# A change to a kernel

A Trainium2 kernel in Tile for eight cores. Each change is traced through the code before it is run; then its result is given, and at the end why.

## The inputs

From the reference program:

~~~python
D_MODEL = 1024
BATCH = 1
SEQ = 256
DEPTH = 2
CHUNK = 64
N_MIXERS = 2
CONV_WIDTH = 31
HGRN_EXPAND = 128
HGRN_HEADS = D_MODEL // HGRN_EXPAND
HEAD_K = HGRN_EXPAND
HEAD_V = D_MODEL // HGRN_HEADS
FFN_DIM = 2816
N_EXPERTS = 8
TOP_K = 2
EXPERT_DIM = 3584
N_EVEN = (DEPTH + 1) // 2
N_ODD = DEPTH // 2
EPS = 1e-6
kernel_name = "hybrid_conformer_hgrn2_moe_trunk"
_drawn_inputs = setup_float32
def setup_float32(seed: int = 0) -> dict:
    key = jax.random.key(0)
    ks = jax.random.split(key, 24)
    d, f32 = D_MODEL, jnp.float32
    def nrm(k, shape, fan_in, scale=1.0):
        return jax.random.normal(k, shape, f32) * (scale * fan_in ** -0.5)
    def gain(k, shape):
        return 1.0 + 0.05 * jax.random.normal(k, shape, f32)
    def bias(k, shape):
        return 0.02 * jax.random.normal(k, shape, f32)
    return {
        "x": jax.random.normal(ks[0], (BATCH, SEQ, d), f32),
        "norm_g": gain(ks[1], (DEPTH, 4, d)),
        "conv_w_in": nrm(ks[2], (N_EVEN, d, 2 * d), d),
        "conv_b_in": bias(ks[3], (N_EVEN, 2 * d)),
        "conv_dw_w": nrm(ks[4], (N_EVEN, CONV_WIDTH, d), CONV_WIDTH),
        "conv_dw_b": bias(ks[5], (N_EVEN, d)),
        "conv_ln_g": gain(ks[6], (N_EVEN, d)),
        "conv_ln_b": bias(ks[7], (N_EVEN, d)),
        "conv_w_out": nrm(ks[8], (N_EVEN, d, d), d),
        "conv_b_out": bias(ks[9], (N_EVEN, d)),
        "hgrn_w_in": nrm(ks[10], (N_ODD, d, 4 * d), d),
        "hgrn_lower_bounds": 0.5 * jax.random.normal(ks[11], (DEPTH, d), f32),
        "hgrn_norm_g": gain(ks[12], (N_ODD, HEAD_V)),
        "hgrn_w_out": nrm(ks[13], (N_ODD, d, d), d),
        "ffn_w_gu": nrm(ks[14], (N_EVEN, d, 2 * FFN_DIM), d),
        "ffn_w_down": nrm(ks[15], (N_EVEN, FFN_DIM, d), FFN_DIM),
        "moe_router": nrm(ks[16], (N_ODD, d, N_EXPERTS), d),
        "moe_w_gu": nrm(ks[17], (N_ODD, N_EXPERTS, d, 2 * EXPERT_DIM), d),
        "moe_w_down": nrm(ks[18], (N_ODD, N_EXPERTS, EXPERT_DIM, d), EXPERT_DIM),
    }
def setup_float32(seed=0):
    import zlib
    import numpy as np
    out = dict(_drawn_inputs(seed))
    spreads = {}
    factors = {}
    for name, (base, spread) in spreads.items():
        noise = np.random.default_rng([zlib.crc32(name.encode()), seed]).standard_normal(out[name].shape)
        drawn = base * np.exp(spread * noise) if base else spread * noise
        out[name] = __import__('jax').numpy.asarray(drawn.astype(out[name].dtype))
    for name, factor in factors.items():
        out[name] = (out[name] * factor).astype(out[name].dtype)
    return out
def setup_inputs():
    return {k: jnp.asarray(v).astype(jnp.bfloat16) for k, v in setup_float32(0).items()}
~~~

## The kernel

This version passes the check below. Parts that the changes do not touch are left out, as marked.

~~~python
import numpy as np
import concourse.bass as bass
from concourse import mybir
ALL = ("core_a", "core_b", "hbm")
BF = mybir.dt.bfloat16
FH = mybir.dt.float16
F32 = mybir.dt.float32
AF = mybir.ActivationFunctionType
OP = mybir.AluOpType
LNEXP = "natural_log_exp_and_others"
SILU = "silu_and_others"
GROUPS = [list(range(8))]
EPS = 1e-6
TAPS = [w for i in range(13) for w in ((i, 18 + i) if i < 13 else ())] + list(range(13, 18))
T = 256
TL = 32
C = 256
def input_shard_spec():
    return {
        "conv_dw_w": (None, None, ALL),
        "conv_dw_b": (None, ALL),
        "hgrn_lower_bounds": (None, ALL),
        "hgrn_w_out": (None, ALL, None),
        "ffn_w_down": (None, ALL, None),
        "moe_w_gu": (None, ALL, None, None),
        "moe_w_down": (None, ALL, None, None),
    }
def decay_sums():
    a, t = np.arange(128)[:, None], np.arange(128)[None, :]
    out = np.zeros((128, 10, 128), np.float32)
    def halves(L):
        mid = t // (2 * L) * (2 * L) + L
        return (a >= mid) & (a <= t), (a < mid) & (a > t)
# ... lines 34 to 42 left out
    return out.astype(np.float16)
def _raw(inst):
    return getattr(inst, "ins", inst)
def kernel(tc, ins, outs):
    nc = tc.nc
    V, S, G, PE, SP = nc.vector, nc.scalar, nc.gpsimd, nc.tensor, nc.sync
    def gate(dma, inst):
        a, b = _raw(dma), _raw(inst)
        tc.add_manual_dep(a, b.name, mybir.DependencyInfo(mybir.DependencyClass.Sync, mybir.DependencyReason.DATA), reason="pace the weight loads")
    def paced(inst, loads):
        for o, a in loads:
            gate(SP.dma_start(out=o, in_=a), inst)
    def bcast(dst, src, kind, pattern):
        with tc.collective(replica_groups=GROUPS, shared_outs=[dst], sems=1) as cc:
            (r,) = cc.sems
            inc = cc.remote_dma_broadcast_einops(dst, src, remote_sem=r, **{kind: pattern})
            cc.wait_inc(r, inc, acquire=[dst])
            return cc.last_trigger
    pid = SP.partition_id()
# ... lines 62 to 66 left out
    ):
        def ps(shape, dt=F32):
            return psp.tile(shape, dt, name="ps", tag="ps")
        identb = per.tile([128, 128], BF, name="identb")
        identh = per.tile([128, 128], FH, name="identh")
        identf = per.tile([128, 128], F32, name="identf")
        onesm = per.tile([128, 128], BF, name="onesm")
        ones1 = per.tile([128, 128], BF, name="ones1")
        onesh = per.tile([128, 128], BF, name="onesh")
        epst = per.tile([128, 1], F32, name="epst")
        iota_c = per.tile([128, C], F32, name="iota_c")
        triu = per.tile([128, 128], BF, name="triu")
# ... lines 79 to 84 left out
        pj = pjp.tile([128, 128], F32, name="pj")
        def fill(n):
            for _ in range(n):
                PE.matmul(pj[:], onesm[:], onesm[:], start=True, stop=True)
        vec = per.tile([128, 128], F32, name="vec")
        hT = per.tile([128, 8, TL], F32, name="hT")
        eid = per.tile([128, 1], F32, name="eid")
        etab = nc.inline_tensor(np.arange(8, dtype=np.float32).reshape(8, 1), name="etab")
        ctab = nc.inline_tensor(decay_sums(), name="ctab")
        def gcol(l, n):
            c = (l * 4 + n) * 8
            return vec[:, c:c + 8].unsqueeze(2).to_broadcast([128, 8, TL])
        def rstd(out, mean_sq, n):
            tmp = (per.tile([128, TL], F32, name="rtmp", tag="rtmp") if n <= TL else big_tmp)
            S.activation(out=tmp[:, 0:n], in_=mean_sq, func=AF.Ln, bias=epst[:])
            return S.activation(out=out, in_=tmp[:, 0:n], func=AF.Exp, scale=-0.5)
        def v3(c):
            return vecb[:, c:c + 8].unsqueeze(2).to_broadcast([128, 8, TL])
        def tok(t, k, j=None):
            a = t[:, k] if j is None else t[:, k, 4 * j:4 * j + 4]
            return a.rearrange("p r t -> p (r t)")
        def flat(ap):
            return ap.rearrange("p a b -> p (a b)")
        gsrc = ins["moe_w_gu"][0, 0].rearrange("(m p) f -> p m f", p=128)
        dsrc = ins["moe_w_down"][0, 0].rearrange("(m p) f -> p m f", p=128)
        def gu_halves(tiles, j):
            return [(t[:, :, h * 512:(h + 1) * 512], gsrc[:, :, h * 3584 + i * 512:h * 3584 + (i + 1) * 512])
                    for i, t in ((j, tiles[j]),) for h in range(2)]
        wgu = [per.tile([128, 8, 1024], BF, name=f"wgu{j}") for j in range(4)]
        first = [l for j in range(4) for l in gu_halves(wgu, j)]
        with tc.sbuf_pool(name="early", bufs=1) as ea:
            wfg = ea.tile([128, 8, 704], BF, name="wfg")
            wfd = ea.tile([128, 3, 1024], BF, name="wfd")
            whi = ea.tile([128, 8, 512], BF, name="whi")
            who = ea.tile([128, 1024], BF, name="who")
            sg = ea.tile([128, T], F32, name="sg")
            hid = ea.tile([128, 3, T], FH, name="hid")
            fs, ee, l1, le, l2, qs, es, sq_, qq, so, os_, og, ro, big_tmp, eq0 = [ea.tile([128, T], F32, name=n) for n in ("fs", "ee", "l1", "le", "l2", "qs", "es", "sg_", "qq", "so", "os", "og", "ro", "bt", "eq0")]
            qd, kd, osq = [ea.tile([128, T], BF, name=n) for n in ("qd", "kd", "osq")]
            gl, lk = [ea.tile([128, 2, 128], FH, name=n) for n in ("gl", "lk")]
            ex = [ea.tile([128, 2, T], FH, name=f"ex{i}") for i in range(2)]
            vv = ea.tile([128, 2, 128], FH, name="vv")
            at = ea.tile([128, 3, 128], FH, name="at")
            on = ea.tile([128, T], FH, name="on")
            qls = {L: ea.tile([128, T // (2 * L), L], FH, name=f"ql{L}") for L in (16, 32, 64, 128)}
            cons = ea.tile([128, 10, 128], FH, name="cons")
            lbrow = ea.tile([128, 128], F32, name="lbrow")
            one = ea.tile([128, 1], F32, name="one")
            lbf = ea.tile([128, 128], F32, name="lbf")
            conv_pool = tc.sbuf_pool(name="conv", bufs=1, side="right")
            cv = conv_pool.__enter__()
            wout = cv.tile([128, 8, 1024], BF, name="wout")
            xt = cv.tile([128, 2, 1024], BF, name="xt")
            rows = cv.tile([128, 128], BF, name="rows")
            xo = cv.tile([TL, 1024], BF, name="xo")
            win = cv.tile([128, 8, 256], BF, name="win")
            diag = cv.tile([128, 31, 128], BF, name="diag")
            rowb = cv.tile([32, 128], BF, name="rowb")
            brow = cv.tile([1, 1024], BF, name="brow")
            V.memset(at[:, 0:2, :], 0.0)
            cmask = ea.tile([128, 128], F32, name="cmask")
            V.memset(rows[96:128, :], 0.0)
            V.memset(rowb[:], 0.0)
            for j in range(2):
                SP.dma_start(out=xt[:, j, :], in_=ins["x"][0, j * 128:(j + 1) * 128, :])
            S.dma_start(out=rows[0:64, :], in_=ins["norm_g"][:].rearrange("l n (m p) -> (l n m) p", p=128))
            S.dma_start(out=rows[64:95, :], in_=ins["conv_dw_w"][0])
            S.dma_start(out=rows[95:96, :], in_=ins["conv_dw_b"][:])
            SP.dma_start(out=rows[96:98, :], in_=ins["conv_b_in"][:].rearrange("o (h c) -> (o h) c", h=2)[:, bass.ds(pid * 128, 128)])
            S.preload_act_table_set(LNEXP)
            for h in (1, 0):
                SP.dma_start(out=win[:, :, h * 128:(h + 1) * 128],
                             in_=ins["conv_w_in"][0].rearrange("(m p) c -> p m c", p=128)[:, :, bass.ds(pid * 128 + h * 1024, 128)])
            SP.dma_start(out=rowb[0:8, :], in_=ins["conv_ln_g"][0].rearrange("(m p) -> m p", p=128))
            SP.dma_start(out=rowb[8:16, :], in_=ins["conv_ln_b"][0].rearrange("(m p) -> m p", p=128))
            SP.dma_start(out=rowb[16:18, :], in_=ins["hgrn_lower_bounds"][:])
            SP.dma_start(out=rowb[18:19, :], in_=ins["hgrn_norm_g"][:])
            SP.dma_start(out=xo[:], in_=ins["x"][0, bass.ds(pid * TL, TL), :])
            SP.dma_start(out=wout[:], in_=ins["conv_w_out"][0].rearrange("(m p) c -> p m c", p=128))
            SP.dma_start(out=brow[:], in_=ins["conv_b_out"][:])
            SP.dma_start(out=eid[:], in_=etab[bass.ds(pid, 1), :].to_broadcast([128, 1]))
            wr = per.tile([128, 8, 8], BF, name="wr")
            SP.dma_start(out=wr[:], in_=ins["moe_router"][0].rearrange("(m p) e -> p m e", p=128))
            SP.dma_start(out=cons[:], in_=ctab[:, :, :])
            ms = cv.tile([128, 2], F32, name="ms")
            rs = cv.tile([128, 2], F32, name="rs")
            junk = cv.tile([128, 1024], BF, name="junk")
            junk2 = cv.tile([128, 1024], BF, name="junk2")
            V.tensor_copy(out=identb[:], in_=identf[:])
            V.tensor_copy(out=identh[:], in_=identf[:])
            fill(22)
            tps = [ps([128, 4, T], BF) for _ in range(2)]
            for j in range(2):
# ... lines 178 to 180 left out
            PE.transpose(pv[:], rows[:], identb[:])
            S.activation(out=junk[:], in_=xt[:, 0, :], func=AF.Square, scale=1.0 / 32.0, accum_out=ms[:, 0:1])
            V.scalar_tensor_tensor(out=junk2[:], in0=xt[:, 1, :], scalar=1.0 / 1024.0, in1=xt[:, 1, :], op0=OP.mult, op1=OP.mult, accum_out=ms[:, 1:2])
            V.tensor_copy(out=vec[:], in_=pv[:])
            xnT = cv.tile([128, 8, T], FH, name="xnT")
            for m in range(0, 8, 2):
                V.tensor_scalar(out=xnT[:, m, :], in0=tps[0][:, m // 2, :], scalar1=vec[:, m:m + 1], scalar2=None, op0=OP.mult)
            for m in range(1, 8, 2):
                S.activation(out=xnT[:, m, :], in_=tps[1][:, m // 2, :], func=AF.Copy, scale=vec[:, m:m + 1])
            rstd(rs[:], ms[:], 2)
            S.preload_act_table_set(SILU)
            rl = cv.tile([128, 2, 128], F32, name="rl")
            rall0 = cv.tile([128, T], F32, name="rall0")
            for j in range(2):
                V.tensor_copy(out=rl[:, j, :], in_=rs[:, j:j + 1].to_broadcast([128, 128]))
            sm = per.tile([128, 8], F32, name="sm")
            vecb = cv.tile([128, 32], F32, name="vecb")
            def tap(e, w):
                e.tensor_scalar(out=diag[:, w, :], in0=identb[:], scalar1=vec[:, 64 + w:65 + w], scalar2=0.5, op0=OP.mult, op1=OP.mult)
            V.tensor_scalar(out=sm[:, 0:1], in0=vec[:, 97:98], scalar1=0.5, scalar2=None, op0=OP.mult)
# ... lines 201 to 214 left out
            th = cv.tile([128, T], F32, name="th")
            av = cv.tile([128, T], F32, name="av")
            upad = cv.tile([128, 30 + T], FH, name="upad")
# ... lines 218 to 229 left out
            V.tensor_tensor(out=sm[:, 1:2], in0=vecb[:, 17:18], in1=vecb[:, 16:17], op=OP.subtract)
            S.activation(out=sm[:, 2:3], in_=sm[:, 1:2], func=AF.Tanh, scale=0.5)
            S.preload_act_table_set(LNEXP)
            V.tensor_scalar(out=sm[:, 3:4], in0=sm[:, 2:3], scalar1=0.5, scalar2=0.5, op0=OP.mult, op1=OP.add)
            V.tensor_scalar(out=sm[:, 4:5], in0=sm[:, 2:3], scalar1=-0.5, scalar2=0.5, op0=OP.mult, op1=OP.add)
# ... lines 235 to 239 left out
            plb = ps([128, 128])
            PE.matmul(plb[:], lbf[:], identf[:], start=True, stop=True)
            S.copy(out=lbrow[:], in_=plb[:])
            yc = cv.tile([128, T], FH, name="yc")
            e0 = V.tensor_scalar(out=yc[:], in0=pc[:], scalar1=vec[:, 95:96], scalar2=None, op0=OP.add)
            paced(e0, [(wfg[:, :, h * 352:(h + 1) * 352], ins["ffn_w_gu"][0].rearrange("(m p) c -> p m c", p=128)[:, :, bass.ds(pid * 352 + h * 2816, 352)]) for h in range(2)]
                  + [(wfd[:, 0:2, :], ins["ffn_w_down"][0, 0:256, :].rearrange("(m p) c -> p m c", p=128)), (wfd[0:96, 2, :], ins["ffn_w_down"][0, 256:352, :])])
            ya = per.tile([128, 8, TL], FH, name="ya")
            bcast(ya[:], yc[:], "rearrange", "R p (S t) -> S p R t")
            G.iota(iota_c[:], pattern=[[1, C]], base=0, channel_multiplier=0, allow_small_or_imprecise_dtypes=True)
            G.memset(triu[:], 1.0)
            G.affine_select(out=triu[:], in_=triu[:], pattern=[[1, 128]], compare_op=OP.is_gt, fill=0.0, base=0, channel_multiplier=-1)
            G.memset(cmask[:], 1.0)
            G.affine_select(out=cmask[:], in_=cmask[:], pattern=[[1, 128]], compare_op=OP.is_ge, fill=0.0, base=0, channel_multiplier=-1)
            px = ps([128, 8, TL], BF)
            for m in range(8):
                PE.transpose(px[:, m, :], xo[:, m * 128:(m + 1) * 128], identb[0:TL, 0:TL])
            V.tensor_copy(out=hT[:], in_=px[:])
            fill(14)
            pm = ps([128, TL])
            for m in range(8):
                PE.matmul(pm[:], onesm[:], ya[:, m, :], start=(m == 0), stop=(m == 7))
            y0 = cv.tile([128, 8, TL], F32, name="y0")
            V.tensor_tensor(out=y0[:], in0=ya[:], in1=pm[:].unsqueeze(1).to_broadcast([128, 8, TL]), op=OP.subtract)
            ysq = cv.tile([128, 8, TL], BF, name="ysq")
            S.activation(out=ysq[:], in_=y0[:], func=AF.Square)
            yg = cv.tile([128, 8, TL], F32, name="yg")
            V.tensor_tensor(out=yg[:], in0=y0[:], in1=v3(0), op=OP.mult)
            fill(14)
            pvv = ps([128, TL])
            for m in range(8):
                PE.matmul(pvv[:], onesm[:], ysq[:, m, :], start=(m == 0), stop=(m == 7))
            rv = cv.tile([128, TL], F32, name="rv")
# ... lines 273 to 276 left out
            z = cv.tile([128, 8, TL], FH, name="z")
# ... lines 278 to 285 left out
            def msq(src, dst_rs, warm=8):
                sq = per.tile([128, 8, TL], BF, name="sq", tag="sq")
                S.activation(out=sq[:], in_=src, func=AF.Square)
                p = ps([128, TL])
                fill(warm)
                for m in range(8):
                    PE.matmul(p[:], onesm[:], sq[:, m, :], start=(m == 0), stop=(m == 7))
                return rstd(dst_rs[:], p[:], TL)
            def b3(r):
                return r[:].unsqueeze(1).to_broadcast([128, 8, TL])
            def residual(u, l, n, out):
                r = per.tile([128, TL], F32, name="rr", tag="rr")
                ug = per.tile([128, 8, TL], F32, name="ug", tag="ug")
                msq(u, r)
                V.tensor_tensor(out=ug[:], in0=u, in1=gcol(l, n), op=OP.mult)
                V.tensor_tensor(out=ug[:], in0=ug[:], in1=b3(r), op=OP.mult)
                gb = lambda a: a.rearrange("p (g b) t -> p g b t", b=2)
                return V.tensor_tensor(out=out, in0=gb(hT[:]), in1=gb(ug[:]), op=OP.add)
            def residual_gather(u, l, n, l2, n2, loads, table=SILU):
                r = per.tile([128, TL], F32, name="rr", tag="rr")
                ug = per.tile([128, 8, TL], F32, name="ug", tag="ug")
                u2 = per.tile([128, 8, TL], F32, name="u2", tag="u2")
                hg = per.tile([128, 8, TL], F32, name="hg", tag="hg")
                hn = per.tile([128, 8, TL], FH, name="hn", tag="hn")
                V.tensor_tensor(out=hg[:], in0=hT[:], in1=gcol(l2, n2), op=OP.mult)
                msq(u, r)
                V.tensor_tensor(out=ug[:], in0=u, in1=gcol(l, n), op=OP.mult)
                V.tensor_tensor(out=u2[:], in0=ug[:], in1=gcol(l2, n2), op=OP.mult)
                V.tensor_tensor(out=u2[:], in0=u2[:], in1=b3(r), op=OP.mult)
                sent = V.tensor_tensor(out=hn[:], in0=hg[:], in1=u2[:], op=OP.add)
                dst = per.tile([128, 8, 8, TL], FH, name="ag", tag="ag")
                r2 = per.tile([128, TL], F32, name="r2", tag="r2")
                rall = per.tile([128, 8, TL], F32, name="rall", tag="rall")
                with tc.collective(replica_groups=GROUPS, shared_outs=[dst[:], rall[:]], sems=2) as cc:
                    i0 = cc.remote_dma_broadcast_einops(dst[:], hn[:], remote_sem=cc.sems[0], repeat="R p m t -> S p m R t")
                    V.tensor_tensor(out=ug[:], in0=ug[:], in1=b3(r), op=OP.mult)
                    V.tensor_tensor(out=hT[:], in0=hT[:], in1=ug[:], op=OP.add)
                    got = msq(hT[:], r2, 20)
                    if table != LNEXP:
                        S.preload_act_table_set(table)
                    i1 = cc.remote_dma_broadcast_einops(rall[:], r2[:], remote_sem=cc.sems[1], repeat="R p t -> S p R t")
                    cc.wait_inc(cc.sems[0], i0, acquire=[dst[:]])
                    cc.wait_inc(cc.sems[1], i1, acquire=[rall[:]])
                paced(got, loads)
                return dst, rall[:].rearrange("p r t -> p (r t)")
            def columns(rall):
                p = ps([128, 2])
                for j in range(2):
                    PE.matmul(p[:, j:j + 1], rall[0:1, j * 128:(j + 1) * 128], identf[0:1, 0:1], start=True, stop=True)
                c = per.tile([128, 2], F32, name="rcol", tag="rcol")
                V.tensor_copy(out=c[:], in_=p[:])
                return c
            def reduce_scatter(nk, lhs, rhs, loads, reg=None):
                part = per.tile([128, 8, T], FH, name="part", tag="part")
                dst = [per.tile([128, 8, 4, TL], FH, name=f"rsd{h}", tag=f"rsd{h}") for h in range(2)]
                with tc.collective(replica_groups=GROUPS, shared_outs=[d[:] for d in dst], sems=2) as cc:
                    inc = []
                    for h in range(2):
                        for q in range(2 * h, 2 * h + 2):
                            p = ps([128, 2, T])
                            for mm in range(2):
                                m = q * 2 + mm
                                for k in range(nk):
                                    if reg is not None and k:
                                        PE.matmul(p[:, mm, :].shape_from_register(reg), lhs(k, m), rhs(k).shape_from_register(reg), start=False, stop=True)
                                    else:
                                        PE.matmul(p[:, mm, :], lhs(k, m), rhs(k), start=(k == 0), stop=(k == nk - 1))
                            if q % 2:
                                last = V.tensor_copy(out=part[:, 2 * q:2 * q + 2, :], in_=p[:])
                            else:
                                S.copy(out=part[:, 2 * q:2 * q + 2, :], in_=p[:])
                        inc.append(cc.remote_dma_broadcast_einops(dst[h][:], part[:, 4 * h:4 * h + 4, :], remote_sem=cc.sems[h], rearrange="R p m (S t) -> S p R m t"))
                    for h in range(2):
                        cc.wait_inc(cc.sems[h], inc[h], acquire=[dst[h][:]])
                paced(last, loads)
                fill(24)
                p = ps([128, 8, TL])
                for h in range(2):
                    for r in range(8):
                        PE.matmul(flat(p[:, 4 * h:4 * h + 4, :]), identh[:], dst[h][:, r].rearrange("p m t -> p (m t)"), start=(r == 0), stop=(r == 7))
                return p
            conv_pool.__exit__(None, None, None)
            hg_loads = ([(whi[:, :, h * 128:(h + 1) * 128], ins["hgrn_w_in"][0].rearrange("(m p) c -> p m c", p=128)[:, :, bass.ds(pid * 128 + h * 1024, 128)]) for h in (0, 1, 3, 2)]
                        + [(who[:], ins["hgrn_w_out"][0])])
            mid_pool = tc.sbuf_pool(name="mid", bufs=1, side="right", reuse_waits="tile")
            mid = mid_pool.__enter__()
            wgu += [mid.tile([128, 8, 1024], BF, name=f"wgu{j}") for j in (4, 5)]
            first += [l for j in (4, 5) for l in gu_halves(wgu, j)]
            u1, rall = residual_gather(po[:], 0, 1, 0, 2, hg_loads + first[0:1])
            fill(16)
            FT = (128, 128, 96)
            up = [ea.tile([128, T], F32, name=f"up{i}") for i in range(2)]
            for j in range(3):
                n = FT[j]
                pg, pu = ps([128, T]), ps([128, T])
                for p, off in ((pg, 0), (pu, 352)):
                    for k in range(8):
                        PE.matmul(p[0:n, :], wfg[:, k, off + j * 128:off + j * 128 + n], tok(u1, k), start=(k == 0), stop=(k == 7))
                V.tensor_tensor(out=sg[0:n, :], in0=pg[0:n, :], in1=rall[0:n, :], op=OP.mult)
                S.activation(out=sg[0:n, :], in_=sg[0:n, :], func=AF.Silu)
                V.tensor_tensor(out=up[j % 2][0:n, :], in0=pu[0:n, :], in1=rall[0:n, :], op=OP.mult)
                V.tensor_tensor(out=hid[0:n, j, :], in0=sg[0:n, :], in1=up[j % 2][0:n, :], op=OP.mult)
            S.preload_act_table_set(LNEXP)
            fill(8)
            u = reduce_scatter(3, lambda k, m: wfd[0:FT[k], k, m * 128:(m + 1) * 128], lambda k: hid[0:FT[k], k, :], first[1:2])
            u2, rall = residual_gather(u[:], 0, 3, 1, 0, first[2:6], LNEXP)
            fill(16)
            pf, pvt = ps([128, 2, 128]), ps([128, 2, 128])
            pq, pog = ps([128, T]), ps([128, T])
            def proj(p, h):
                for k in range(8):
                    PE.matmul(p[:], whi[:, k, h * 128:(h + 1) * 128], tok(u2, k), start=(k == 0), stop=(k == 7))
            def proj_t(p, h):
                for j in range(2):
                    for k in range(8):
                        PE.matmul(p[:, j, :], tok(u2, k, j), whi[:, k, h * 128:(h + 1) * 128], start=(k == 0), stop=(k == 7))
            proj(pq, 0)
            proj_t(pf, 1)
            rcol = columns(rall)
            proj(pog, 3)
            proj_t(pvt, 2)
            f2 = lambda t: t[:].rearrange("p (j k) -> p j k", j=2)
            for j in range(2):
                V.tensor_scalar(out=f2(fs)[:, j, :], in0=pf[:, j, :], scalar1=rcol[:, j:j + 1], scalar2=-10.4, op0=OP.mult, op1=OP.max)
            V.tensor_tensor(out=qs[:], in0=pq[:], in1=rall, op=OP.mult)
            S.activation(out=ee[:], in_=fs[:], func=AF.Exp, scale=-1.0)
            S.activation(out=l1[:], in_=ee[:], func=AF.Ln, bias=one[:])
            V.tensor_tensor(out=f2(le), in0=f2(ee), in1=lbrow[:].unsqueeze(1).to_broadcast([128, 2, 128]), op=OP.mult)
            S.activation(out=l2[:], in_=le[:], func=AF.Ln, bias=one[:])
# ... lines 415 to 421 left out
            pX = [ps([128, 2, T]) for _ in range(3)]
            def sums(p, i, js, kinds, key):
                for j in js:
                    o = p[:, i, j * 128:(j + 1) * 128]
                    PE.matmul(o, gl[:, j, :], cons[:, kinds[j], :], start=True, stop=(key[j] is None))
                    if key[j] is not None:
                        PE.matmul(o, lk[:, j, :], key[j], start=False, stop=True)
# ... lines 429 to 446 left out
            for i, L in enumerate((128, 64, 32, 16)):
                e = ex[i // 2][:, i % 2, :].rearrange("p (s h l) -> p s h l", h=2, l=L)
                V.tensor_tensor(out=qls[L][:], in0=e[:, :, 1, :], in1=qq[:].rearrange("p (s h l) -> p s h l", h=2, l=L)[:, :, 1, :], op=OP.mult)
                for s in range(T // (2 * L)):
                    s0 = 2 * L * s
                    j, o = s0 // 128, s0 % 128
                    dst = pA2[:] if L == 128 else pA[o:o + L, j, o + L:o + 2 * L]
                    PE.matmul(dst, e[:, s, 0, :], qls[L][:, s, :], start=True, stop=True)
            for j in range(2):
                S.activation(out=vv[:, j, :], in_=pvt[:, j, :], func=AF.Copy, scale=rcol[:, j:j + 1])
            S.copy(out=at[:, 2, :], in_=pA2[:])
            for j in range(2):
                V.copy_predicated(out=at[:, j, :], mask=cmask[:].bitcast(mybir.dt.uint32), data=pA[:, j, :])
            V.scalar_tensor_tensor(out=so[:], in0=os_[:], scalar=sm[:, 6:7], in1=so[:], op0=OP.mult, op1=OP.mult)
            pO = ps([128, T])
            PE.matmul(pO[:, 0:128], vv[:, 0, :], at[:, 0, :], start=True, stop=True)
            PE.matmul(pO[:, 128:256], vv[:, 0, :], at[:, 2, :], start=True, stop=False)
            PE.matmul(pO[:, 128:256], vv[:, 1, :], at[:, 1, :], start=False, stop=True)
            S.activation(out=osq[:], in_=pO[:], func=AF.Square)
            V.tensor_tensor(out=og[:], in0=pO[:], in1=so[:], op=OP.mult)
            pR = ps([128, T])
            PE.matmul(pR[:], onesh[:], osq[:], start=True, stop=True)
            rstd(ro[:], pR[:], T)
            V.tensor_tensor(out=on[:], in0=og[:], in1=ro[:], op=OP.mult)
            u = reduce_scatter(1, lambda k, m: who[:, m * 128:(m + 1) * 128], lambda k: on[:], first[6:7])
        with tc.sbuf_pool(name="late", bufs=1, reuse_waits="tile") as la:
            he = la.tile([128, 28, C], BF, name="he")
            xe = la.tile([128, 8, C], BF, name="xe")
            ut = la.tile([128, 2, 1024], FH, name="ut", tag="ut")
            sge = [la.tile([128, 2, C], F32, name=f"sge{i}") for i in range(2)]
            Pm = la.tile([128, 2, C], BF, name="Pm")
            Pg = la.tile([128, 2, C], FH, name="Pg")
            gsel = [la.tile([128, T], FH, name="gsel0"), la.tile([128, T], BF, name="gsel1")]
            wd = [la.tile([128, 4, 1024], BF, name=f"wd{j}") for j in range(5)]
            wgu += [la.tile([128, 8, 1024], BF, name="wgu6")]
            wd = [t[:] for t in wd] + [wgu[0][:, 0:4, :], wgu[0][:, 4:8, :]]
            u3, rall = residual_gather(u[:], 1, 1, 1, 2, first[7:12] + gu_halves(wgu, 6) + [(wd[j], dsrc[:, 4 * j:4 * j + 4, :]) for j in range(5)])
            fill(16)
            pus = [ps([128, 2, C]) for _ in range(2)]
            for i in range(2):
                G.memset(sge[i][:], 0.0)
                V.memset(pus[i][:], 0.0)
            pl = ps([128, 2, 8])
            for j in range(2):
                for k in range(8):
                    PE.matmul(pl[:, j, :], tok(u3, k, j), wr[:, k, :], start=(k == 0), stop=(k == 7))
            lg = la.tile([128, 2, 8], F32, name="lg")
            mx = la.tile([128, 2, 8], F32, name="mx")
            mi = la.tile([128, 2, 8], mybir.dt.uint32, name="mi")
            df = la.tile([128, 2], F32, name="df")
            pw = la.tile([128, 2, 2], F32, name="pw")
            eq = la.tile([128, 2, 2], F32, name="eq")
            mif = la.tile([128, 2, 2], F32, name="mif")
            mk = la.tile([128, 2], F32, name="mk")
            mkb = la.tile([128, 2], BF, name="mkb")
            pos = la.tile([128, 2], F32, name="pos")
            gt = la.tile([128, 2], F32, name="gt")
            ci = la.tile([1, 1], mybir.dt.int32, name="ci")
            cf = la.tile([1, 3], F32, name="cf")
            cw = la.tile([1, 2], mybir.dt.int32, name="cw")
# ... lines 507 to 543 left out
            for q in range(4):
# ... lines 545 to 551 left out
                if q % 2:
                    V.tensor_scalar(out=o, in0=a, scalar1=1.0, scalar2=None, op0=OP.mult)
                else:
                    S.activation(out=o, in_=a, func=AF.Copy)
            V.tensor_scalar(out=pw[:, :, 1], in0=pw[:, :, 0], scalar1=-0.5, scalar2=0.5, op0=OP.mult, op1=OP.add)
            V.tensor_scalar(out=pw[:, :, 0], in0=pw[:, :, 0], scalar1=0.5, scalar2=0.5, op0=OP.mult, op1=OP.add)
# ... lines 558 to 561 left out
            for i, w in enumerate((512.0, 256.0)):
                V.tensor_scalar(out=cf[:, i:i + 1], in0=cf[:, 2:3], scalar1=128.5, scalar2=w, op0=OP.is_gt, op1=OP.mult)
            V.tensor_scalar(out=cw[:], in0=cf[:, 0:2], scalar1=1.0, scalar2=None, op0=OP.max)
            ye = la.tile([128, 2, 1024], BF, name="ye", tag="ut")
            G.memset(ye[:, 1, :], 0.0)
            for j2 in range(14):
                pg, pu = ps([128, 2, C]), pus[j2 % 2]
                for h, p in enumerate((pg, pu)):
                    for i in range(2):
                        j = 2 * j2 + i
                        for k in range(8):
                            PE.matmul(p[:, i, :].shape_from_register(pr[0]), wgu[j // 4][:, k, h * 512 + (j % 4) * 128:h * 512 + (j % 4) * 128 + 128], xe[:, k, :].shape_from_register(pr[0]), start=(k == 0), stop=(k == 7))
                if j2 == 1:
                    for i in (5, 6):
                        SP.dma_start(out=wd[i], in_=dsrc[:, 4 * i:4 * i + 4, :])
                g = sge[j2 % 2]
                S.activation(out=g[:].shape_from_register(er[S][0]), in_=pg[:].shape_from_register(er[S][0]), func=AF.Silu)
                V.tensor_tensor(out=he[:, 2 * j2:2 * j2 + 2, :], in0=g[:], in1=pu[:], op=OP.mult)
            S.preload_act_table_set(LNEXP)
            pt = ps([128, 2, T], FH)
            for c in range(2):
                for j in range(2):
                    PE.transpose(pt[:, c, j * 128:(j + 1) * 128], Pg[:, j, c * 128:(c + 1) * 128], identh[:])
            for c in range(2):
                V.tensor_copy(out=gsel[c][:], in_=pt[:, c, :])
            n_512 = nc.values_load(cw[0:1, 0:1], engines=[PE.engine, S.engine, V.engine], min_val=1, max_val=512, skip_runtime_bounds_check_because="1 or 512")
            n_256 = nc.values_load(cw[0:1, 1:2], engines=[PE.engine], min_val=1, max_val=256, skip_runtime_bounds_check_because="1 or 256")
            for reg, n in zip(pr[1:], (n_512, n_256)):
                PE.move_shape([reg], [[(1, n)]])
            for e in (S, V):
                e.move_shape([er[e][1]], [[(1, n_512)]])
            pY = [[ps([128, 512]) for _ in range(2)] for _ in range(2)]
            for j in range(28):
                for h in range(2):
                    w = wd[j // 4][:, j % 4, h * 512:(h + 1) * 512]
                    PE.matmul(pY[0][h][:], he[:, j, 0:128], w, start=(j == 0), stop=(j == 27))
                    PE.matmul(pY[1][h][:].shape_from_register(pr[1]), he[:, j, 128:256], w.shape_from_register(pr[1]), start=(j == 0), stop=(j == 27))
            for c in range(2):
                f = (lambda ap, e: ap) if c == 0 else (lambda ap, e: ap.shape_from_register(er[e][1]))
                S.activation(out=f(ye[:, c, 0:512], S), in_=f(pY[c][0][:], S), func=AF.Copy)
                V.tensor_scalar(out=f(ye[:, c, 512:1024], V), in0=f(pY[c][1][:], V), scalar1=1.0, scalar2=None, op0=OP.mult)
            u = reduce_scatter(2, lambda k, m: ye[:, k, m * 128:(m + 1) * 128], lambda k: gsel[k][:], [], pr[2])
            hf2 = per.tile([128, 2, TL, 4], F32, name="hf2", tag="hg")
            residual(u[:], 1, 3, hf2[:].rearrange("p b t g -> p g b t"))
            pf2 = ps([128, 2, 128])
            for b in range(2):
                PE.transpose(pf2[:, b, :], hf2[:, b].rearrange("p t g -> p (t g)"), identf[:])
            fo = la.tile([128, 256], BF, name="fo")
            V.tensor_copy(out=fo[:], in_=pf2[:].rearrange("p b c -> p (b c)"))
            fin = per.tile([128, 8, 256], BF, name="fin", tag="ag")
            bcast(fin[:], fo[:], "repeat", "R p f -> S p R f")
            SP.dma_start(out=outs[0][0].flatten().rearrange("(r p f) -> p r f", r=8, p=128), in_=fin[:])
        mid_pool.__exit__(None, None, None)
~~~

## The check

Each version is built for the chip and then run in the instruction-level simulator with its race detector on. The run must end, and the outputs must be finite and agree with the reference within bounds. A version can fail by a data race, a semaphore race, a deadlock, NaN or inf, wrong values, a read of memory that it has not written, or a refusal by the build. The simulator fills memory that was never written with NaN and refuses most reads of bytes that still belong to an earlier tile. Tile gives a tile its slot at its first write; tiles of one tag take their slots in the order in which the code first writes them, while other ready work may be reordered; a deadlock over slots is found when the kernel is built.

## Change 1, to the kernel above

~~~diff
--- before.py
+++ after.py
@@ -108,8 +108,8 @@
         gsrc = ins["moe_w_gu"][0, 0].rearrange("(m p) f -> p m f", p=128)
         dsrc = ins["moe_w_down"][0, 0].rearrange("(m p) f -> p m f", p=128)
         def gu_halves(tiles, j):
-            return [(t[:, :, h * 512:(h + 1) * 512], gsrc[:, :, h * 3584 + i * 512:h * 3584 + (i + 1) * 512])
-                    for i, t in ((j, tiles[j]),) for h in range(2)]
+            return [(tiles[j][:, k:k + 4, h * 512:(h + 1) * 512], gsrc[:, k:k + 4, h * 3584 + j * 512:h * 3584 + (j + 1) * 512])
+                    for h in range(2) for k in (0, 4)]
         wgu = [per.tile([128, 8, 1024], BF, name=f"wgu{j}") for j in range(4)]
         first = [l for j in range(4) for l in gu_halves(wgu, j)]
         with tc.sbuf_pool(name="early", bufs=1) as ea:
@@ -166,6 +166,7 @@
             wr = per.tile([128, 8, 8], BF, name="wr")
             SP.dma_start(out=wr[:], in_=ins["moe_router"][0].rearrange("(m p) e -> p m e", p=128))
             SP.dma_start(out=cons[:], in_=ctab[:, :, :])
+            SP.dma_start(out=first[0][0], in_=first[0][1])
             ms = cv.tile([128, 2], F32, name="ms")
             rs = cv.tile([128, 2], F32, name="rs")
             junk = cv.tile([128, 1024], BF, name="junk")
@@ -243,7 +244,7 @@
             yc = cv.tile([128, T], FH, name="yc")
             e0 = V.tensor_scalar(out=yc[:], in0=pc[:], scalar1=vec[:, 95:96], scalar2=None, op0=OP.add)
             paced(e0, [(wfg[:, :, h * 352:(h + 1) * 352], ins["ffn_w_gu"][0].rearrange("(m p) c -> p m c", p=128)[:, :, bass.ds(pid * 352 + h * 2816, 352)]) for h in range(2)]
-                  + [(wfd[:, 0:2, :], ins["ffn_w_down"][0, 0:256, :].rearrange("(m p) c -> p m c", p=128)), (wfd[0:96, 2, :], ins["ffn_w_down"][0, 256:352, :])])
+                  + [(wfd[:, 0:2, :], ins["ffn_w_down"][0, 0:256, :].rearrange("(m p) c -> p m c", p=128)), (wfd[0:96, 2, :], ins["ffn_w_down"][0, 256:352, :])] + first[1:3])
             ya = per.tile([128, 8, TL], FH, name="ya")
             bcast(ya[:], yc[:], "rearrange", "R p (S t) -> S p R t")
             G.iota(iota_c[:], pattern=[[1, C]], base=0, channel_multiplier=0, allow_small_or_imprecise_dtypes=True)
@@ -335,7 +336,7 @@
                 c = per.tile([128, 2], F32, name="rcol", tag="rcol")
                 V.tensor_copy(out=c[:], in_=p[:])
                 return c
-            def reduce_scatter(nk, lhs, rhs, loads, reg=None):
+            def reduce_scatter(nk, lhs, rhs, loads):
                 part = per.tile([128, 8, T], FH, name="part", tag="part")
                 dst = [per.tile([128, 8, 4, TL], FH, name=f"rsd{h}", tag=f"rsd{h}") for h in range(2)]
                 with tc.collective(replica_groups=GROUPS, shared_outs=[d[:] for d in dst], sems=2) as cc:
@@ -346,10 +347,7 @@
                             for mm in range(2):
                                 m = q * 2 + mm
                                 for k in range(nk):
-                                    if reg is not None and k:
-                                        PE.matmul(p[:, mm, :].shape_from_register(reg), lhs(k, m), rhs(k).shape_from_register(reg), start=False, stop=True)
-                                    else:
-                                        PE.matmul(p[:, mm, :], lhs(k, m), rhs(k), start=(k == 0), stop=(k == nk - 1))
+                                    PE.matmul(p[:, mm, :], lhs(k, m), rhs(k), start=(k == 0), stop=(k == nk - 1))
                             if q % 2:
                                 last = V.tensor_copy(out=part[:, 2 * q:2 * q + 2, :], in_=p[:])
                             else:
@@ -359,6 +357,8 @@
                         cc.wait_inc(cc.sems[h], inc[h], acquire=[dst[h][:]])
                 paced(last, loads)
                 fill(24)
+                return gathered_sum(dst)
+            def gathered_sum(dst):
                 p = ps([128, 8, TL])
                 for h in range(2):
                     for r in range(8):
@@ -371,7 +371,7 @@
             mid = mid_pool.__enter__()
             wgu += [mid.tile([128, 8, 1024], BF, name=f"wgu{j}") for j in (4, 5)]
             first += [l for j in (4, 5) for l in gu_halves(wgu, j)]
-            u1, rall = residual_gather(po[:], 0, 1, 0, 2, hg_loads + first[0:1])
+            u1, rall = residual_gather(po[:], 0, 1, 0, 2, hg_loads + first[3:5])
             fill(16)
             FT = (128, 128, 96)
             up = [ea.tile([128, T], F32, name=f"up{i}") for i in range(2)]
@@ -387,8 +387,8 @@
                 V.tensor_tensor(out=hid[0:n, j, :], in0=sg[0:n, :], in1=up[j % 2][0:n, :], op=OP.mult)
             S.preload_act_table_set(LNEXP)
             fill(8)
-            u = reduce_scatter(3, lambda k, m: wfd[0:FT[k], k, m * 128:(m + 1) * 128], lambda k: hid[0:FT[k], k, :], first[1:2])
-            u2, rall = residual_gather(u[:], 0, 3, 1, 0, first[2:6], LNEXP)
+            u = reduce_scatter(3, lambda k, m: wfd[0:FT[k], k, m * 128:(m + 1) * 128], lambda k: hid[0:FT[k], k, :], first[5:7])
+            u2, rall = residual_gather(u[:], 0, 3, 1, 0, first[7:15], LNEXP)
             fill(16)
             pf, pvt = ps([128, 2, 128]), ps([128, 2, 128])
             pq, pog = ps([128, T]), ps([128, T])
@@ -468,7 +468,7 @@
             PE.matmul(pR[:], onesh[:], osq[:], start=True, stop=True)
             rstd(ro[:], pR[:], T)
             V.tensor_tensor(out=on[:], in0=og[:], in1=ro[:], op=OP.mult)
-            u = reduce_scatter(1, lambda k, m: who[:, m * 128:(m + 1) * 128], lambda k: on[:], first[6:7])
+            u = reduce_scatter(1, lambda k, m: who[:, m * 128:(m + 1) * 128], lambda k: on[:], first[15:17])
         with tc.sbuf_pool(name="late", bufs=1, reuse_waits="tile") as la:
             he = la.tile([128, 28, C], BF, name="he")
             xe = la.tile([128, 8, C], BF, name="xe")
@@ -480,7 +480,9 @@
             wd = [la.tile([128, 4, 1024], BF, name=f"wd{j}") for j in range(5)]
             wgu += [la.tile([128, 8, 1024], BF, name="wgu6")]
             wd = [t[:] for t in wd] + [wgu[0][:, 0:4, :], wgu[0][:, 4:8, :]]
-            u3, rall = residual_gather(u[:], 1, 1, 1, 2, first[7:12] + gu_halves(wgu, 6) + [(wd[j], dsrc[:, 4 * j:4 * j + 4, :]) for j in range(5)])
+            def wd_half(j, h):
+                return wd[j][:, :, h * 512:(h + 1) * 512], dsrc[:, 4 * j:4 * j + 4, h * 512:(h + 1) * 512]
+            u3, rall = residual_gather(u[:], 1, 1, 1, 2, first[17:24] + gu_halves(wgu, 6) + [wd_half(j, 0) for j in range(5)])
             fill(16)
             pus = [ps([128, 2, C]) for _ in range(2)]
             for i in range(2):
@@ -572,8 +574,8 @@
                         for k in range(8):
                             PE.matmul(p[:, i, :].shape_from_register(pr[0]), wgu[j // 4][:, k, h * 512 + (j % 4) * 128:h * 512 + (j % 4) * 128 + 128], xe[:, k, :].shape_from_register(pr[0]), start=(k == 0), stop=(k == 7))
                 if j2 == 1:
-                    for i in (5, 6):
-                        SP.dma_start(out=wd[i], in_=dsrc[:, 4 * i:4 * i + 4, :])
+                    for o, a in [wd_half(i, 0) for i in (5, 6)] + [wd_half(i, 1) for i in range(7)]:
+                        SP.dma_start(out=o, in_=a)
                 g = sge[j2 % 2]
                 S.activation(out=g[:].shape_from_register(er[S][0]), in_=pg[:].shape_from_register(er[S][0]), func=AF.Silu)
                 V.tensor_tensor(out=he[:, 2 * j2:2 * j2 + 2, :], in0=g[:], in1=pu[:], op=OP.mult)
@@ -584,23 +586,50 @@
                     PE.transpose(pt[:, c, j * 128:(j + 1) * 128], Pg[:, j, c * 128:(c + 1) * 128], identh[:])
             for c in range(2):
                 V.tensor_copy(out=gsel[c][:], in_=pt[:, c, :])
-            n_512 = nc.values_load(cw[0:1, 0:1], engines=[PE.engine, S.engine, V.engine], min_val=1, max_val=512, skip_runtime_bounds_check_because="1 or 512")
-            n_256 = nc.values_load(cw[0:1, 1:2], engines=[PE.engine], min_val=1, max_val=256, skip_runtime_bounds_check_because="1 or 256")
+            n_512 = nc.values_load(cw[0:1, 0:1], engines=[PE.engine], min_val=1, max_val=512, skip_runtime_bounds_check_because="1 or 512")
+            n_256 = nc.values_load(cw[0:1, 1:2], engines=[PE.engine, S.engine, V.engine], min_val=1, max_val=256, skip_runtime_bounds_check_because="1 or 256")
             for reg, n in zip(pr[1:], (n_512, n_256)):
                 PE.move_shape([reg], [[(1, n)]])
             for e in (S, V):
-                e.move_shape([er[e][1]], [[(1, n_512)]])
+                e.move_shape([er[e][1]], [[(1, n_256)]])
             pY = [[ps([128, 512]) for _ in range(2)] for _ in range(2)]
-            for j in range(28):
-                for h in range(2):
+            part = per.tile([128, 8, T], FH, name="part", tag="part")
+            dst = [per.tile([128, 8, 4, TL], FH, name=f"rsd{h}", tag=f"rsd{h}") for h in range(2)]
+            def down(h, js):
+                for j in js:
                     w = wd[j // 4][:, j % 4, h * 512:(h + 1) * 512]
                     PE.matmul(pY[0][h][:], he[:, j, 0:128], w, start=(j == 0), stop=(j == 27))
                     PE.matmul(pY[1][h][:].shape_from_register(pr[1]), he[:, j, 128:256], w.shape_from_register(pr[1]), start=(j == 0), stop=(j == 27))
-            for c in range(2):
-                f = (lambda ap, e: ap) if c == 0 else (lambda ap, e: ap.shape_from_register(er[e][1]))
-                S.activation(out=f(ye[:, c, 0:512], S), in_=f(pY[c][0][:], S), func=AF.Copy)
-                V.tensor_scalar(out=f(ye[:, c, 512:1024], V), in0=f(pY[c][1][:], V), scalar1=1.0, scalar2=None, op0=OP.mult)
-            u = reduce_scatter(2, lambda k, m: ye[:, k, m * 128:(m + 1) * 128], lambda k: gsel[k][:], [], pr[2])
+            def spread(h):
+                for c in range(2):
+                    f = (lambda ap, e: ap) if c == 0 else (lambda ap, e: ap.shape_from_register(er[e][1]))
+                    o = h * 512
+                    S.activation(out=f(ye[:, c, o:o + 256], S), in_=f(pY[c][h][:, 0:256], S), func=AF.Copy)
+                    V.tensor_scalar(out=f(ye[:, c, o + 256:o + 512], V), in0=f(pY[c][h][:, 256:512], V), scalar1=1.0, scalar2=None, op0=OP.mult)
+            def combine(h):
+                for q in range(2 * h, 2 * h + 2):
+                    p = ps([128, 2, T])
+                    for mm in range(2):
+                        m = q * 2 + mm
+                        PE.matmul(p[:, mm, :], ye[:, 0, m * 128:(m + 1) * 128], gsel[0][:], start=True, stop=False)
+                        PE.matmul(p[:, mm, :].shape_from_register(pr[2]), ye[:, 1, m * 128:(m + 1) * 128], gsel[1][:].shape_from_register(pr[2]), start=False, stop=True)
+                    if q % 2:
+                        V.tensor_copy(out=part[:, 2 * q:2 * q + 2, :], in_=p[:])
+                    else:
+                        S.copy(out=part[:, 2 * q:2 * q + 2, :], in_=p[:])
+                return cc.remote_dma_broadcast_einops(dst[h][:], part[:, 4 * h:4 * h + 4, :], remote_sem=cc.sems[h], rearrange="R p m (S t) -> S p R m t")
+            with tc.collective(replica_groups=GROUPS, shared_outs=[d[:] for d in dst], sems=2) as cc:
+                down(0, range(28))
+                spread(0)
+                down(1, range(6))
+                inc = [combine(0)]
+                down(1, range(6, 28))
+                spread(1)
+                inc.append(combine(1))
+                for h in range(2):
+                    cc.wait_inc(cc.sems[h], inc[h], acquire=[dst[h][:]])
+            fill(24)
+            u = gathered_sum(dst)
             hf2 = per.tile([128, 2, TL, 4], F32, name="hf2", tag="hg")
             residual(u[:], 1, 3, hf2[:].rearrange("p b t g -> p g b t"))
             pf2 = ps([128, 2, 128])
~~~

### Trace

1. The hunks in order.
- `gu_halves`: four loads per tile instead of two, each `[128,4,512]` (4-row blocks `k`, halves `h`).
- `first[0]` is issued ungated after `cons`; `first[1:3]` joins the list gated on `e0`.
- `reduce_scatter` loses `reg`; its tail becomes `gathered_sum(dst)`.
- The slices of `first` are renumbered: `3:5`, `5:7`, `7:15`, `15:17`, `17:24`.
- `wd_half(j, h)`: `wd` tiles are loaded by column half, `h=0` of `wd[0]` to `wd[4]` early and the rest at `j2 == 1`.
- `n_512` goes to PE only, `n_256` to PE, S and V; `er[S][1]` and `er[V][1]` now hold `n_256`.
- The down projection is cut into `down`, `spread`, `combine` over halves `h`, inside one collective with two semaphores, using tags `part`, `rsd0`, `rsd1`, `ps`.

2. Does every block of `wgu` still arrive? Per `j` the order is (h0,k0), (h0,k4), (h1,k0), (h1,k4). Four tiles give indices 0..15, tiles 4 and 5 give 16..23. The consumers take 0, 1:3, 3:5, 5:7, 7:15, 15:17, 17:24: contiguous, each once. Index 16 is `wgu4` of `mid`, opened before `first[15:17]` is used. `wgu6` gets its own four. For j=6, h=1 the source columns are 3584+3072..7168, within 7168. The destination `tiles[j][:, k:k+4, h*512:(h+1)*512]` matches in shape. Complete.

3. Is the ungated `first[0]` early write safe? `wgu0` lives in `per`, nothing wrote it before, and its first reader is the matmul at `j2 = 0`. Tile carries the dependency. Closed.

4. Does `wd` arrive in full before `down`? The list comprehension in `residual_gather(...)` loads `wd_half(j,0)` for j=0..4. At `j2 == 1` the loop issues (5,0), (6,0), then (0..6,1). That is 14 halves of 4 blocks. `down(h, js)` reads `wd[j // 4][:, j % 4, h * 512:(h + 1) * 512]`: j=0 reads wd0 block 0, j=13 reads wd3 block 1, j=27 reads wd6 block 3. All are covered.
   `wd[5]` and `wd[6]` are `wgu[0]`, read at `j // 4 == 0`, that is j=0..3, j2=0 and 1. The DMA lines stand after the matmuls of j2=1, so the WAR edge is recorded against all of them. A half row is 1024 bytes, above the 512-byte figure. The SP queue waits on PE matmuls that need no later SP load. No cycle there.

5. Function scoping: `gathered_sum` is defined right after `reduce_scatter`, before the first call. `cc` in `combine` is the enclosing function's name bound by the `with`, and `combine` is called only inside it. `dst` and `part` are bound before. The other two `reduce_scatter` calls pass no `reg`. Closed by definition order.

6. Does the reordered accumulation break PSUM bits? Each `pY[c][h]` is `[128,512]` F32, 2 KiB, one bank. `down(0, range(28))` starts at j=0 and stops at j=27 for `h=0`; `down(1, range(6))` starts the `h=1` group, `combine(0)` uses other `ps` tiles, and `down(1, range(6, 28))` continues with `start=False`. Different live tiles hold different banks, so the start in `combine` cannot clear the bits of `pY[.][1]`. In `combine`, `p[:, 0, :]` finishes both matmuls before `p[:, 1, :]` starts in the same bank, so the clear hurts no open sum.

7. Slots of `ps`: four `pY` tiles are live at most, with two freed by `spread(0)`. `combine(0)` takes two tiles in turn, each drained by S or V. The number of bufs is in left-out lines; the earlier code kept four `pY` and then the same `p` tiles, and here `pY[.][0]` is released before `combine(0)` first writes its `p`. The first-write order is pY[0][0], pY[1][0], pY[0][1], pY[1][1], then p, p, then p, p. No wait on a later tile appears.

8. Collective: `inc[0]`, `inc[1]` wait on `cc.sems[0]` and `cc.sems[1]`, one broadcast each, acquiring `dst[0]`, `dst[1]`. `part` halves 0:4 and 4:8 are filled by q=0,1 and q=2,3. This is the shape of the former loop, with compute between. Each wait has one sender set.

9. Registers next. `cw` is `max(cf*, 1)`, with `cf[:, 0:1]` = 512 and `cf[:, 1:2]` = 256 where `cf[:, 2:3] > 128.5`, else 0. So (n_512, n_256) is (512,256) or (1,1). PE has `pr[1]` = n_512, `pr[2]` = n_256; S and V have n_256. For the large case: matmul into `pY[1][h]` writes 512 columns, S reads 0:256, V reads 256:512. Consistent.

10. The small case, n=1. `PE.matmul(pY[1][h][:].shape_from_register(pr[1]), ...)` writes one column, column 0, in all 28 steps. S in `spread` reads `pY[1][h][:, 0:256]` with count 1: column 0, written. V reads `f(pY[c][h][:, 256:512], V)` with count 1, starting at column 256. Who wrote column 256 of `pY[1][h]`? The only writer of that tile is the matmul of `down`, and it stops after column 0. Before the change V read `pY[c][1][:]` from column 0, which the matmul did write; the split of each bank between S and V moves V's start past the single written column.

11. Could something else have filled it? `pY` is created just before with `ps([128, 512])`, with no memset printed between it and `down`; those lines are all present. `G.memset(ye[:, 1, :], 0.0)` fills the destination only. The contrast with `V.memset(pus[i][:], 0.0)` and `G.memset(sge[i][:], 0.0)`, tiles read wider than the register writes them, fits this: there the unwritten columns are prepared. The bank was used by an earlier `ps` tile, so column 256 holds another tile's bytes or unwritten ones. A PSUM bank is not cleared by a start matmul: the Trainium skill's PSUM page says that `first_mm` clears bits, not data.

12. Is n=1 reached? The lines that form `cf[:, 2:3]` are left out; the threshold 128.5 against `C = 256` and the second token block `c=1` indicate a count of tokens for the core's expert. With 256 tokens and two choices each, eight experts share 512, so at most three counts can exceed 128. At least five cores would run n=1. The read of column 256 happens there for both h=0 and h=1. If the bytes were let through, a slot beyond the count has a zero column in `gsel[1]`, so a finite stale value would vanish; but the check refuses the read itself.

13. Weighing. Loads, bits, slots and semaphores close. The fault met first is V's read of `pY[1][0][:, 256:257]` in `spread(0)`, on any core with few tokens and on every schedule. The forecast is a refused read of stale or unwritten PSUM; the remaining doubt is the unprinted count and how the simulator treats such a read.

Verdict before the run: it reads memory that it has not written, or goes out of bounds (chance of passing: 8 in 100).

### Result

The version read memory that it had not written, or went out of bounds.

~~~text
concourse.bass_interp.WorkerFailure: Worker process crashed during simulation: 1 (exit code 1), 2 (exit code 1), 3 (exit code 1), 4 (exit code 1), 5 (exit code 1), 6 (exit code 1), 7 (exit code 1), 8 (exit code 1)
Worker 1 raised RuntimeError: Attempt to read data for psum tensor ps_1977 (id: 77) accessed memory that's potentially conflicting with
- ps_1842 (line 69, id: 71)
(The other workers' errors are in this exception's `raised`, and on stderr.)
~~~

## Trying a fix

Steps 10 and 11 found this fault: `ps_1977` fits `pY[1][0]`, whose column 256 V reads with count 1 though only column 0 was written, and `ps_1842` is an earlier `ps` tile in that bank. Column 256 of both `pY[1][h]` needs a finite value.

~~~diff
--- before.py
+++ after.py
@@ -594,4 +594,6 @@
                 e.move_shape([er[e][1]], [[(1, n_256)]])
             pY = [[ps([128, 512]) for _ in range(2)] for _ in range(2)]
+            for p in pY[1]:
+                V.memset(p[:, 256:257], 0.0)
             part = per.tile([128, 8, T], FH, name="part", tag="part")
             dst = [per.tile([128, 8, 4, TL], FH, name=f"rsd{h}", tag=f"rsd{h}") for h in range(2)]
~~~

With count 1 the matmul leaves column 256 alone, so V copies a zero; with 512 the first matmul overwrites it. The `pus` tiles already rely on this pattern. The memsets put the first writes of both `pY[1]` tiles before those of `pY[0]`, but no more than four `pY` tiles are live. What remains is a fault in the split collective or the slots that the early stop hid. Chance of passing: 86 in 100.

The patched version passed the check.

The run confirms that a written column 256 in both `pY[1][h]` lets the check pass; the patched version was not run on a chip. The memsets cure the fault, since V now copies a zero. They keep the split between S and V, but add two V instructions for which the first matmuls into these tiles must wait. Another place was `cw`, with a floor of 257 for its first entry.

## Why change 1 failed

The check refuses most reads of bytes that still belong to an earlier tile. A register that shortens a write does not move the start of a later reader. Before the change both engines started at column 0 of their bank, which the matmul always writes.

On a chip stale bytes would reach `ye[:, 1, o + 256]`; they vanish if finite and if `gsel[1]` is zero there, which rests on left-out lines.

The trace in hindsight. The forecast was right. Step 10 decided it, and step 11 ruled out a fill.

Step 12 leaned on left-out lines for the count and for the zeros of `gsel[1]`. It is false in "zero column": `gsel` is the transpose of `Pg`, so a slot beyond the count would be a zero row. It also calls `c=1` a token block, where `c` counts blocks of 128 slots. Its bound holds: 4 × 129 = 516 exceeds 512, so at most three cores exceed 128. The first result settles the doubt left in step 13, whether the short case runs and whether the read is refused.

To carry over. When a change splits a tile's columns between two engines while a register sets how many columns the producer writes, work out the smallest register value and check that every column each reader takes, counted from its own start, was written by that producer or by an earlier fill of the same tile.
